# A change to a kernel

A Trainium2 kernel in Tile for eight cores. Each change is traced through the code before it is run; then its result is given, and at the end why.

## The reference

~~~python
import math
import jax, jax.numpy as jnp
from jax import lax
import numpy as np
D_MODEL = 1024
BATCH = 1
SEQ = 1024
DEPTH = 1
CHUNK = 64
HEAD_DIM = 64
D_MIX = D_MODEL
ROPE_THETA = 10000.0
NORM_EPS = 1e-6
SUBLN_EPS = 1e-5
NEG_INF = -1e30
SWA_WIDTH = D_MIX // 2
SWA_HEADS = SWA_WIDTH // HEAD_DIM
SWA_KV_HEADS = 2
SWA_GROUP = SWA_HEADS // SWA_KV_HEADS
SWA_WINDOW = 128
SWA_WINDOW_CHUNKS = SWA_WINDOW // CHUNK
DIFF_WIDTH = D_MIX - SWA_WIDTH
DIFF_HEADS = DIFF_WIDTH // (2 * HEAD_DIM)
Q_BLOCK = 128
Q_A = SWA_HEADS * HEAD_DIM
K_A = SWA_KV_HEADS * HEAD_DIM
V_A = SWA_KV_HEADS * HEAD_DIM
G_A = SWA_WIDTH
Q_B = DIFF_HEADS * 2 * HEAD_DIM
K_B = DIFF_HEADS * 2 * HEAD_DIM
V_B = DIFF_HEADS * 2 * HEAD_DIM
G_B = DIFF_WIDTH
IN_COLS = [Q_A, K_A, V_A, G_A, Q_B, K_B, V_B, G_B]
SPLITS = [int(v) for v in np.cumsum(IN_COLS)[:-1]]
D_IN = int(sum(IN_COLS))
kernel_name = "hymba_swa_sink_diffattn_gated_trunk"
def rmsnorm(x, w, eps):
    xf = x.astype(jnp.float32)
    y = xf * lax.rsqrt(jnp.mean(xf * xf, axis=-1, keepdims=True) + eps)
    return y.astype(x.dtype) * w
def rope_tables(seq, dim):
    inv_freq = 1.0 / (ROPE_THETA ** (jnp.arange(0, dim, 2, dtype=jnp.float32) / dim))
    pos = jnp.arange(seq, dtype=jnp.float32)
    freqs = pos[:, None] * inv_freq[None, :]
    emb = jnp.concatenate([freqs, freqs], axis=-1)
    return jnp.cos(emb), jnp.sin(emb)
def apply_rope(x, cos, sin):
    shape = (cos.shape[0],) + (1,) * (x.ndim - 3) + (cos.shape[1],)
    c, s = cos.reshape(shape), sin.reshape(shape)
    xf = x.astype(jnp.float32)
    x1, x2 = jnp.split(xf, 2, axis=-1)
    rot = jnp.concatenate([-x2, x1], axis=-1)
    return (xf * c + rot * s).astype(x.dtype)
def chunk_band(t, n_chunks):
    parts = []
    for j in range(n_chunks - 1, 0, -1):
        parts.append(jnp.pad(t, ((0, 0), (j, 0), (0, 0), (0, 0), (0, 0)))[:, :-j])
    parts.append(t)
    return jnp.concatenate(parts, axis=2)
def sliding_window_sink_attention(q, k, v, sinks):
    B, S, _, Dh = q.shape
    nc = S // CHUNK
    qc = q.reshape(B, nc, CHUNK, SWA_KV_HEADS, SWA_GROUP, Dh)
    kb = chunk_band(k.reshape(B, nc, CHUNK, SWA_KV_HEADS, Dh), SWA_WINDOW_CHUNKS)
    vb = chunk_band(v.reshape(B, nc, CHUNK, SWA_KV_HEADS, Dh), SWA_WINDOW_CHUNKS)
    s = jnp.einsum('bnqhgd,bnkhd->bnhgqk', qc, kb).astype(jnp.float32) * (Dh ** -0.5)
    band = SWA_WINDOW_CHUNKS * CHUNK
    offset = SWA_WINDOW_CHUNKS - 1 - jnp.arange(band) // CHUNK
    valid = jnp.arange(nc)[:, None] >= offset[None, :]
    s = jnp.where(valid[None, :, None, None, None, :], s, NEG_INF)
    sink = sinks.astype(jnp.float32).reshape(1, 1, SWA_KV_HEADS, SWA_GROUP, 1, 1)
    sink = jnp.broadcast_to(sink, s.shape[:-1] + (1,))
    p = jax.nn.softmax(jnp.concatenate([s, sink], axis=-1), axis=-1)[..., :-1]
    o = jnp.einsum('bnhgqk,bnkhd->bnqhgd', p.astype(v.dtype), vb)
    return o.reshape(B, S, SWA_HEADS * Dh)
def differential_attention(q, k, v, lam, subln_w, lambda_init):
    B, S, H, _, Dh = q.shape
    nb = S // Q_BLOCK
    qb = jnp.moveaxis(q.reshape(B, nb, Q_BLOCK, H, 2, Dh), 1, 0)
    key_chunk = jnp.arange(S) // CHUNK
    scale = Dh ** -0.5
    def block(args):
        i, qi = args
        q_chunk = (i * Q_BLOCK + jnp.arange(Q_BLOCK)) // CHUNK
        allowed = key_chunk[None, :] <= q_chunk[:, None]
        s = jnp.einsum('bqhtd,bkhtd->bhtqk', qi, k).astype(jnp.float32) * scale
        p = jax.nn.softmax(jnp.where(allowed, s, NEG_INF), axis=-1)
        a = p[:, :, 0] - lam * p[:, :, 1]
        return jnp.einsum('bhqk,bkhe->bqhe', a.astype(v.dtype), v)
    out = lax.map(block, (jnp.arange(nb), qb))
    out = jnp.moveaxis(out, 0, 1).reshape(B, S, H, 2 * Dh)
    out = rmsnorm(out, subln_w, SUBLN_EPS) * (1.0 - lambda_init)
    return out.reshape(B, S, H * 2 * Dh)
def setup_float32(seed: int = 0) -> dict:
    key = jax.random.key(0)
    ks = jax.random.split(key, 12)
    f32 = jnp.float32
    x = jax.random.normal(ks[0], (BATCH, SEQ, D_MODEL), f32)
    norm_w = 1.0 + 0.02 * jax.random.normal(ks[1], (DEPTH, D_MODEL), f32)
    w_in = jax.random.normal(ks[2], (DEPTH, D_MODEL, D_IN), f32) * D_MODEL ** -0.5
    sinks = 0.5 * jax.random.normal(ks[3], (DEPTH, SWA_HEADS), f32)
    lambda_q1 = 0.1 * jax.random.normal(ks[4], (DEPTH, HEAD_DIM), f32)
    lambda_k1 = 0.1 * jax.random.normal(ks[5], (DEPTH, HEAD_DIM), f32)
    lambda_q2 = 0.1 * jax.random.normal(ks[6], (DEPTH, HEAD_DIM), f32)
    lambda_k2 = 0.1 * jax.random.normal(ks[7], (DEPTH, HEAD_DIM), f32)
    subln_w = 1.0 + 0.02 * jax.random.normal(ks[8], (DEPTH, 2 * HEAD_DIM), f32)
    w_o = jax.random.normal(ks[9], (DEPTH, D_MIX, D_MODEL), f32) * D_MIX ** -0.5
    final_norm_w = 1.0 + 0.02 * jax.random.normal(ks[10], (D_MODEL,), f32)
    return {"x": x, "norm_w": norm_w, "w_in": w_in, "sinks": sinks,
            "lambda_q1": lambda_q1, "lambda_k1": lambda_k1,
            "lambda_q2": lambda_q2, "lambda_k2": lambda_k2,
            "subln_w": subln_w, "w_o": w_o, "final_norm_w": final_norm_w}
def reference_float32(x, norm_w, w_in, sinks, lambda_q1, lambda_k1, lambda_q2, lambda_k2,
              subln_w, w_o, final_norm_w):
    B, S, _ = x.shape
    cos, sin = rope_tables(S, HEAD_DIM)
    for l in range(DEPTH):
        lambda_init = 0.8 - 0.6 * math.exp(-0.3 * l)
        h = rmsnorm(x, norm_w[l], NORM_EPS)
        proj = jnp.einsum('bsd,de->bse', h, w_in[l])
        q_a, k_a, v_a, g_a, q_b, k_b, v_b, g_b = jnp.split(proj, SPLITS, axis=-1)
        q_a = apply_rope(q_a.reshape(B, S, SWA_HEADS, HEAD_DIM), cos, sin)
        k_a = apply_rope(k_a.reshape(B, S, SWA_KV_HEADS, HEAD_DIM), cos, sin)
        v_a = v_a.reshape(B, S, SWA_KV_HEADS, HEAD_DIM)
        out_a = sliding_window_sink_attention(q_a, k_a, v_a, sinks[l]) * jax.nn.silu(g_a)
        q_b = apply_rope(q_b.reshape(B, S, DIFF_HEADS, 2, HEAD_DIM), cos, sin)
        k_b = apply_rope(k_b.reshape(B, S, DIFF_HEADS, 2, HEAD_DIM), cos, sin)
        v_b = v_b.reshape(B, S, DIFF_HEADS, 2 * HEAD_DIM)
        lam = (jnp.exp(jnp.sum(lambda_q1[l].astype(jnp.float32) * lambda_k1[l].astype(jnp.float32)))
               - jnp.exp(jnp.sum(lambda_q2[l].astype(jnp.float32) * lambda_k2[l].astype(jnp.float32)))
               + lambda_init)
        out_b = differential_attention(q_b, k_b, v_b, lam, subln_w[l], lambda_init) * jax.nn.silu(g_b)
        mix = jnp.concatenate([out_a, out_b], axis=-1)
        x = x + jnp.einsum('bse,ed->bsd', mix, w_o[l])
    return rmsnorm(x, final_norm_w, NORM_EPS)
_drawn_inputs = setup_float32
def setup_float32(seed=0):
    import zlib
    import numpy as np
    out = dict(_drawn_inputs(seed))
    spreads = {}
    factors = {'norm_w': 3.843,
     'sinks': 64.0,
     'lambda_k1': 5.688,
     'lambda_q2': 6.038,
     'subln_w': 25.096,
     'final_norm_w': 8.493}
    for name, (base, spread) in spreads.items():
        noise = np.random.default_rng([zlib.crc32(name.encode()), seed]).standard_normal(out[name].shape)
        drawn = base * np.exp(spread * noise) if base else spread * noise
        out[name] = __import__('jax').numpy.asarray(drawn.astype(out[name].dtype))
    for name, factor in factors.items():
        out[name] = (out[name] * factor).astype(out[name].dtype)
    return out
def setup_inputs():
    return {k: jnp.asarray(v).astype(jnp.bfloat16) for k, v in setup_float32(0).items()}
def reference(**inputs):
    out = reference_float32(**{k: v.astype(jnp.float32) for k, v in inputs.items()})
    return jax.tree.map(lambda v: v.astype(jnp.bfloat16), out)
~~~

## The kernel

This version passes the check below. Parts that the changes do not touch are left out, as marked.

~~~python
import numpy as np
import ml_dtypes
from concourse import mybir
import concourse.bass as bass
from concourse.libnrt import get_dma_mask_from_physical, logical_to_physical_core_id
F32 = mybir.dt.float32
BF = mybir.dt.bfloat16
AF = mybir.ActivationFunctionType
ALU = mybir.AluOpType
AX = mybir.AxisListType
POOL = mybir.EngineType.Pool
G8 = [list(range(8))]
D, S = 1024, 1024
QK, VB, QA, KVA, GG = 0, 512, 768, 1024, 1152
WC = 1664
BANKS = {
    "warmp": 0, "xT0": 1, "xT1": 2, "nwp": 3, "pqk0": 4, "pqk1": 5, "pv0": 6, "pv1": 7, "pqa1": 1, "pkv1": 2, "pqa0": 3, "pkv0": 0,
    "tq0": 1, "tk0": 2, "tq1": 7, "tk1": 6, "pg10": 0, "sa0": 2, "wtr1": 3, "sa7": 7, "sa1": 2, "r0": 6, "wsa1": 3, "wsb1": 1,
    "sb4": 5, "wtr0": 4, "sa4": 7, "sb5": 6, "sa5": 4, "pg00": 7, "wtp1": 3, "r4": 5, "r1": 6, "ta0": 1, "woa1": 3, "wsa0": 0,
    "wsb0": 2, "ov0": 6, "ta1": 1, "pg11": 4, "tb4": 5, "ov1": 1, "ta4": 6, "sa6": 5, "sb6": 3, "ov4": 6, "sb7": 1, "pg01": 5,
    "wtp0": 2, "r6": 0, "woa0": 2, "ta6": 0, "tb6": 4, "r7": 1, "r5": 6, "sa3": 3, "sa2": 7, "ta7": 1, "tb7": 4, "ov6": 6,
    "ta5": 3, "r2": 1, "r3": 7, "tb5": 2, "ov7": 4, "ta2": 1, "ov5": 2, "ta3": 3, "f1t0": 1, "ov2": 4, "f1t1": 7, "f1t2": 2,
    "f1t3": 6, "f2t0": 5, "ov3": 3, "y0": 1, "y3": 6, "fp0": 2, "f2t3": 3, "y2": 4, "f2t2": 3, "y1": 2, "fp3": 3, "f2t1": 3,
    "fp2": 6, "fp1": 4,
}
SQRT = {1, 2, 3}
ON = {
    "qTe0": "ACT", "kTe0": "ACT", "qTe1": "DVE", "kTe1": "DVE", "swx0": "Pool", "pmG1": "Pool", "pmG0": "Pool", "wte1": "DVE",
    "wpe1": "ACT", "wte0": "ACT", "wpe0": "ACT", "Rc7": "DVE", "oo7": "DVE", "Rc6": "ACT", "oo6": "DVE", "Rc5": "ACT",
    "oo5": "DVE", "Rc4": "DVE", "oo4": "ACT", "Rc3": "DVE", "oo3": "DVE", "Rc2": "DVE", "oo2": "DVE", "Rc1": "ACT",
    "oo1": "DVE", "Rc0": "ACT", "oo0": "ACT", "f1c3": "DVE", "f2c3": "ACT", "f1c2": "DVE", "f2c2": "DVE", "f1c1": "ACT",
    "f2c1": "ACT", "f1c0": "DVE", "f2c0": "DVE",
}
def input_shard_spec():
    return {"x": (None, ("core_b", "hbm"), None)}
def _rope_table():
    pos = np.arange(S, dtype=np.float32)
    inv = (1.0 / (np.float32(10000.0) ** (np.arange(0, 64, 2, dtype=np.float32) / np.float32(64)))).astype(np.float32)
    f = pos[:, None] * inv[None, :]
    return np.concatenate([np.cos(f), np.sin(f)], axis=1).astype(np.float32)
def _consts():
    eye = np.eye(128, dtype=np.float32)
    mk = np.zeros((128, 128), np.float32)
    mk[:64, 64:] = -1e30
    return np.concatenate([eye, -eye, mk, mk.T], axis=1).astype(ml_dtypes.bfloat16)
def _halo_mask():
    m = np.zeros((8, 2, 128), np.float32)
    m[0, :, 64:] = -1e30
    m[4, :, 64:] = -1e30
    return m.reshape(8, 256).astype(ml_dtypes.bfloat16)
def kernel(tc, ins, outs):
# ... lines 52 to 56 left out
    with tc.sbuf_pool(name="sb", bufs=1) as sb, tc.sbuf_pool(name="wk", bufs=3) as wk, \
            tc.psum_pool(name="ps", bufs=1) as ps:
        def T(shape, dt, name):
            return sb.tile(shape, dt, name=name)
        banks = [ps.tile([128, 512], F32, name=f"bk{k}") for k in range(8)]
        def bank(name, shape=None, dt=F32):
            shape = shape or [128, 512]
            n = int(np.prod(shape[1:]))
            t = banks[BANKS[name]][:]
            t = (t.bitcast(BF) if dt == BF else t)[:, 0:n]
            return t.rearrange("p (a b) -> p a b", b=shape[2]) if len(shape) == 3 else t
        qk_r = [T([128, 4, 256], BF, f"qk_r{f}") for f in range(2)]
        v_r = T([128, 4, 2, 130], BF, "v_r")
# ... lines 70 to 75 left out
        with tc.collective(replica_groups=G8, shared_outs=shared, sems=14) as cc, tc.manual_schedule():
            sem = list(cc.sems)
            sent, cur = [0] * 128, [0]
            def arms():
                for arm in tc.SwitchCoreId(engines=[POOL], n=128):
                    me, base = arm.logical % 8, arm.logical - arm.logical % 8
                    ph = [logical_to_physical_core_id(base + r, arm.node_id_4) for r in range(8)]
                    def send(r, dst, src, s):
                        mask = get_dma_mask_from_physical(ph[me], ph[r])
                        cc.remote_dma(dst, src, remote_sem=s, local_sem=sem[13], pid=ph[r] % 8, routing_id=arm.pa.rid,
                                      dma_engine_mask=mask)
                        sent[arm.logical] += bin(mask).count("1")
                    cur[0] = arm.logical
                    yield me, me % 4, me // 4, send
# ... lines 90 to 96 left out
            nc.scalar.dma_start(out=nw8[:], in_=ins["norm_w"][0].rearrange("(k p) -> k p", p=128))
            ident, nident, mqk, mkq = (cst[:, j * 128:(j + 1) * 128] for j in range(4))
            pid = nc.sync.partition_id()
            ra = pid % 4
            cb = pid // 4
            wt = T([128, 8, WC], BF, "wt")
            def wload(dst, n, src, k0, k1):
                return ld(out=wt[:, k0:k1, dst:dst + n], in_=w[k0 * 128:k1 * 128, src].rearrange("(k p) c -> p k c", p=128))
# ... lines 105 to 113 left out
            wload(KVA + 64, 64, bass.ds(cb * 64 + 640, 64), 0, 8)
            hmask = T([1, 256], BF, "hmask")
            ld(out=hmask[:], in_=hmask_d[bass.ds(pid, 1), :])
            sinks = T([128, 4], BF, "sinks")
            ld(out=sinks[:], in_=ins["sinks"][0:1, bass.ds(cb * 4, 4)].partition_broadcast(128))
# ... lines 119 to 123 left out
            def late_loads(after):
                g = wload(GG, 256, bass.ds(cb * 256 + 768, 256), 4, 6)
                wload(GG, 256, bass.ds(cb * 256 + 768, 256), 6, 8)
                tc.add_manual_dep(g.ins, after.ins.name, mybir.DependencyInfo(mybir.DependencyClass.Sync, mybir.DependencyReason.DATA), reason="exchange first")
            warm = T([128, 512], BF, "warm")
            nc.vector.memset(warm[:], 0.0)
            mhalf = T([128, 4], F32, "mhalf")
            nc.gpsimd.memset(mhalf[:], -0.5)
# ... lines 132 to 136 left out
            for p in range(4):
                nc.gpsimd.memset(df[p][:, 128:129], (128 * 1e-5) ** 0.5)
            ones = T([1, 64], BF, "ones")
            nc.gpsimd.memset(ones[:], 1.0)
            a2v = T([128, 2, 2, 130], BF, "a2v")
            nc.gpsimd.memset(a2v[:, :, :, 128:130], 1.0)
# ... lines 143 to 150 left out
            def rsq(a, n):
                nc.gpsimd.tensor_tensor(out=a, in0=a, in1=mhalf[:, 0:n], op=ALU.pow)
            def warmup(n):
                p = bank("warmp")
                for _ in range(n):
                    nc.tensor.matmul(p[:], lhsT=warm[:, 0:128], rhs=warm[:], start=True, stop=True)
            warmup(6)
            hT = [T([128, 8, 128], BF, f"hT{f}") for f in range(2)]
            r_o, r2, rt_o, xT = [], [], [], []
            for f in range(2):
                ss = T([128, 1], F32, f"ss{f}")
                r = T([128, 1], F32, f"r{f}")
                junk = wk.tile([128, D], BF, name="junk")
# ... lines 164 to 185 left out
            def rope(p, nh, t):
                pv = p.rearrange("p (h z d) -> p h z d", h=nh, z=2)
                A = wk.tile([128, nh, 2, 32], F32, name=f"ropeA{nh}")
                B = wk.tile([128, nh, 2, 32], F32, name=f"ropeB{nh}")
                nc.vector.tensor_tensor(out=A[:, 0:nh], in0=pv, in1=t[:, 0:32].unsqueeze(1).unsqueeze(1).to_broadcast([128, nh, 2, 32]), op=ALU.mult)
                for z in range(2):
                    s3 = (t[:, 64:96] if z == 0 else t[:, 32:64]).unsqueeze(1).to_broadcast([128, nh, 32])
                    rope_b[0] = nc.vector.tensor_tensor(out=B[:, 0:nh, z, :], in0=pv[:, :, 1 - z, :], in1=s3, op=ALU.mult)
                return A[:].rearrange("p h z d -> p h (z d)"), B[:].rearrange("p h z d -> p h (z d)")
            def proj(out_, f, c0, n, ks=range(8)):
                for k in ks:
                    nc.tensor.matmul(out_, lhsT=hT[f][:, k, :], rhs=wt[:, k, c0:c0 + n], start=(k == 0), stop=(k == 7))
            for f in range(2):
                t = T([128, 2], F32, f"r2_{f}")
                nc.gpsimd.tensor_scalar(out=t[:, 0:1], in0=r_o[f][:], scalar1=0.5, scalar2=None, op0=ALU.mult)
                nc.gpsimd.tensor_scalar(out=t[:, 1:2], in0=r_o[f][:], scalar1=0.4, scalar2=None, op0=ALU.mult)
                r2.append(t)
            m2 = T([128, 4, 32], F32, "m2")
            mt = [wk.tile([128, 32], F32, name="m2t") for _ in range(2)]
            for c in range(2):
                nc.gpsimd.tensor_tensor(out=mt[c][:], in0=ident[:, c * 64:c * 64 + 32], in1=ident[:, c * 64 + 32:c * 64 + 64], op=ALU.add)
            nc.gpsimd.tensor_tensor(out=m2[:], in0=mt[0][:].unsqueeze(1).to_broadcast([128, 4, 32]), in1=mt[1][:].unsqueeze(1).to_broadcast([128, 4, 32]), op=ALU.add)
            pqk = [bank(f"pqk{f}") for f in range(2)]
# ... lines 209 to 214 left out
            for f in range(2):
                A, B = rope(pqk[f][:], 8, rt_o[f])
                qh, ql, kh = (a2q[f][:, :, c:c + 64] for c in (0, 64, 128))
                q_ = nc.vector.tensor_tensor(out=qf[f][:], in0=A[:, 0:4], in1=B[:, 0:4], op=ALU.add)
                if f == 1:
                    tc.add_manual_dep(gg0.ins, rope_b[0].ins.name, mybir.DependencyInfo(mybir.DependencyClass.Sync, mybir.DependencyReason.DATA), reason="pace")
                nc.gpsimd.tensor_tensor(out=kh, in0=A[:, 4:8], in1=B[:, 4:8], op=ALU.add)
                nc.scalar.copy(out=qh, in_=qf[f][:])
                nc.scalar.copy(out=a2q[f][:, :, 193:256], in_=a2q[f][:, :, 129:192])
                last = (nc.gpsimd if f == 0 else nc.vector).tensor_tensor(out=ql[:, :, 1:64], in0=qf[f][:, :, 1:64], in1=qh[:, :, 1:64], op=ALU.subtract)
                for me, a, b, send in arms():
                    for j in range(4):
# ... lines 227 to 246 left out
            def swa_mm(f):
                pqa[f] = bank(f"pqa{f}", [128, 256])
                proj(pqa[f][:], f, QA, 256)
                pkv[f] = bank(f"pkv{f}", [128, 128])
                proj(pkv[f][:], f, KVA, 128)
            def swa_q(f):
                A, B = rope(pqa[f][:], 4, rt_o[f])
                nc.vector.tensor_tensor(out=qa[f][:], in0=A[:, 0:4], in1=B[:, 0:4], op=ALU.add)
            def kvr(f):
                sw[f"ab{f}"] = rope(pkv[f][:, 0:64], 1, rt_o[f])
            def kvv(f):
                nc.scalar.activation(out=kvn[f][:, 64:128], in_=pkv[f][:, 64:128], func=AF.Copy, scale=r_o[f][:])
            def kvx(f):
                A, B = sw[f"ab{f}"]
                sw[f"kx{f}"] = nc.gpsimd.tensor_tensor(out=kvn[f][:, 0:64], in0=A[:, 0], in1=B[:, 0], op=ALU.add)
                if f == 1:
                    for me, a, b, send in arms():
                        send(4 * b + (a + 1) % 4, kvc[0][64:128, :], kvn[1][64:128, :], sem[3])
                    cc.wait_inc(sem[3], 16, acquire=[kvc[0][64:128, :]])
                else:
                    nc.gpsimd.tensor_copy(out=kvc[1][64:128, :], in_=kvn[0][64:128, :])
                return nc.gpsimd.tensor_copy(out=kvc[f][0:64, :], in_=kvn[f][0:64, :])
            def after(d, t):
                tc.add_manual_dep(d.ins, t.ins.name, mybir.DependencyInfo(mybir.DependencyClass.Sync, mybir.DependencyReason.DATA), reason="pace")
            def load_wo(h, t):
                for k in range(4 * h, 4 * h + 4, 2):
                    d = ld(out=wot[:, k:k + 2, :], in_=wo[k * 128:(k + 2) * 128, :].rearrange("(k p) c -> p k c", p=128))
                    if k == 4 * h:
                        after(d, t)
# ... lines 276 to 286 left out
            def keep_warm(k, n):
                for _ in range(n):
                    nc.tensor.matmul(banks[k][:, 0:128], lhsT=warm[:, 0:128], rhs=warm[:, 0:128], start=True, stop=True)
            OPS = {}
            def evac(name, out, in_, scale=None):
                if ON[name] == "ACT":
                    if scale is None:
                        return nc.scalar.copy(out=out, in_=in_)
                    return nc.scalar.activation(out=out, in_=in_, func=AF.Copy, scale=scale)
                eng = nc.vector if ON[name] == "DVE" else nc.gpsimd
                if scale is None:
                    return eng.tensor_copy(out=out, in_=in_)
                return eng.tensor_scalar(out=out, in0=in_, scalar1=scale, scalar2=None, op0=ALU.mult)
            def op(fn, *args):
                OPS[fn.__name__.rstrip("_") + "".join(str(a) for a in args)] = lambda: fn(*args)
            qT = [T([128, 4, 128], BF, f"qT{f}") for f in range(2)]
            kT = T([128, 4, 2, 128], BF, "kT")
            kTf = kT[:].rearrange("p a f b -> p (a f b)")
            oos = [T([128, 128], BF, f"oo{i}") for i in range(8)]
            v = {}
            def tq(f):
                v[f"tq{f}"] = t = bank(f"tq{f}", [128, 4, 128], BF)
                for i in range(4):
                    nc.tensor.transpose(t[:, i, :], qk_r[f][:, i, 0:128], ident)
            def tk(f):
                v[f"tk{f}"] = t = bank(f"tk{f}", [128, 4, 128], BF)
                for i in range(4):
                    nc.tensor.transpose(t[:, i, :], qk_r[f][:, i, 128:256], ident)
            def qTe(f):
                evac(f"qTe{f}", qT[f][:], v[f"tq{f}"][:])
            def kTe(f):
                evac(f"kTe{f}", kT[:, :, f, :], v[f"tk{f}"][:])
            def S_(h, i):
                n = (i + 1) * 128
                c = 0 if h == "a" else 512
                e = min(n, c + 512)
                v[f"S{h}{i}"] = s_ = bank(f"s{h}{i}")
                nc.tensor.matmul(s_[:, 0:e - c], lhsT=qT[i % 2][:, i // 2, :], rhs=kTf[:, c:e], start=True, stop=(e != n))
                if e == n:
                    nc.tensor.matmul(s_[:, n - 128 - c:n - c], lhsT=mkq, rhs=ident, start=False, stop=True)
            mxs = {i: T([128, 1], BF, f"mx{i}") for i in range(8)}
            mx2 = {i: T([128, 2], F32, f"mx2_{i}") for i in range(4, 8)}
            def M_(h, i):
                n = min((i + 1) * 128 - (512 if h == "b" else 0), 512)
                nc.vector.reduce_max(out=(mxs[i][:] if i < 4 else mx2[i][:, (h == "b"):(h == "b") + 1]), in_=v[f"S{h}{i}"][:, 0:n], axis=AX.X)
            def Mx(i):
                nc.vector.tensor_tensor(out=mxs[i][:], in0=mx2[i][:, 0:1], in1=mx2[i][:, 1:2], op=ALU.max)
            def R(i):
                v[f"R{i}"] = t = bank(f"r{i}", [128, 128])
                nc.tensor.matmul(t[:], lhsT=mxs[i][:].to_broadcast([128, 128]), rhs=nident, start=True, stop=True)
            def Rc(i):
                evac(f"Rc{i}", qT[i % 2][64:65, i // 2, :], v[f"R{i}"][64:65, :])
            pts = {}
            def T_(h, i):
                if i not in pts:
                    pts[i] = T([128, i + 1, 128], BF, f"pt{i}")
                c = 0 if h == "a" else 4
                m = min(4, i + 1 - c)
                v[f"T{h}{i}"] = st = bank(f"t{h}{i}")
                for j in range(c, c + m):
                    o = st[:, (j - c) * 128:(j - c + 1) * 128]
                    nc.tensor.matmul(o, lhsT=kT[:, j // 2, j % 2, :], rhs=qT[i % 2][:, i // 2, :], start=True, stop=(j != i))
                    if j == i:
                        nc.tensor.matmul(o, lhsT=mqk, rhs=ident, start=False, stop=True)
            def E_(h, i):
                c = 0 if h == "a" else 4
                m = min(4, i + 1 - c)
                nc.scalar.activation(out=pts[i][:, c:c + m, :].rearrange("p a b -> p (a b)"), in_=v[f"T{h}{i}"][:, 0:m * 128], func=AF.Exp, scale=0.125)
            def V(i):
                v[f"V{i}"] = ov = bank(f"ov{i}", [128, 130])
                for j in range(i + 1):
                    nc.tensor.matmul(ov[:, 0:129], lhsT=pts[i][:, j, :], rhs=v_r[:, j // 2, j % 2, 0:129], start=(j == 0), stop=(j == i))
            rcs = T([128, 8], F32, "rcs")
            def rc(i):
                nc.vector.reciprocal(out=rcs[:, i:i + 1], in_=v[f"V{i}"][:, 128:129])
            def oo(i):
                evac(f"oo{i}", oos[i][:], v[f"V{i}"][:, 0:128], rcs[:, i:i + 1])
            osent = set()
            def os(i):
                p = i // 2
                for me, a, b, send in arms():
                    g = 2 * b + a // 2
                    for k in range(4):
                        send((i % 2) * 4 + k, ob[p][g * 32:(g + 1) * 32, a % 2, :], oos[i][k * 32:(k + 1) * 32, :], sem[5 + p])
                osent.add(i)
                if i ^ 1 in osent:
                    cc.wait_inc(sem[5 + p], 4 * 16 + 4 * 8, acquire=[ob[p][:]])
            for f in range(2):
                for fn in (tq, tk, qTe, kTe):
                    op(fn, f)
            for i in range(8):
                for h in ("a", "b")[:1 + (i > 3)]:
                    for fn in (S_, M_, T_, E_):
                        op(fn, h, i)
                for fn in (R, Rc, V, rc, oo, os) + ((Mx,) if i > 3 else ()):
                    op(fn, i)
            us = [T([128, 2, 256], F32, f"u{f}") for f in range(2)]
            ths = [T([128, 2, 256], F32, f"th{f}") for f in range(2)]
            pmo = [T([128, 2, 256], BF, f"pmo{f}") for f in range(2)]
            def pg(f, c, k):
                if k == 0:
                    v[f"pg{f}{c}"] = bank(f"pg{f}{c}", [128, 256])
                proj(v[f"pg{f}{c}"][:], f, GG + 256 * c, 256, (2 * k, 2 * k + 1))
            def th(f, c):
                nc.scalar.activation(out=ths[f][:, c, :], in_=v[f"pg{f}{c}"][:], func=AF.Tanh, scale=r2[f][:, 0:1])
            def u(f, c):
                nc.vector.scalar_tensor_tensor(out=us[f][:, c, :], in0=ths[f][:, c, :], scalar=1.0, in1=v[f"pg{f}{c}"][:], op0=ALU.add, op1=ALU.mult)
            def pmG(f):
                evac(f"pmG{f}", pmo[f][:, :, 128:256], us[f][:, 1, :].rearrange("p (h d) -> p h d", h=2), r2[f][:, 1:2])
            for f in range(2):
                for c in range(2):
# ... lines 398 to 406 left out
            def swq(f):
                sw[f"q{f}"] = rope(pqa[f][:], 4, rt_o[f])
            def swx(f):
                A, B = sw[f"q{f}"]
                (nc.vector if ON["swx0"] == "DVE" else nc.gpsimd).tensor_tensor(out=qa[f][:], in0=A[:, 0:4], in1=B[:, 0:4], op=ALU.add)
            def wtr(f):
                v[f"wtr{f}"] = t = bank(f"wtr{f}", [128, 4, 128], BF)
                for j in range(2):
                    nc.tensor.transpose(t[:, j, :], qa[f][:, 2 * j:2 * j + 2, :].rearrange("p z d -> p (z d)"), ident)
                for j, s_ in ((1, kvn[f]), (0, kvc[f])):
                    for z in range(2):
                        nc.tensor.transpose(t[z * 64:(z + 1) * 64, 2 + j, :], s_[:, 0:64], ident)
            def wte(f):
                evac(f"wte{f}", qkaT[f][:], v[f"wtr{f}"][:])
            def wsca(f):
                v[f"sz{f}0"] = bank(f"wsa{f}", [128, 2, 128])
            def wsc(f):
                qkT = qkaT[f]
                v[f"sz{f}1"] = bank(f"wsb{f}", [128, 2, 128])
                if f == 0:
                    for z in range(2):
                        nc.tensor.matmul(v[f"sz{f}{z}"][0:64].rearrange("p a b -> p (a b)"), lhsT=ones[:], rhs=hmask[:], start=True, stop=False)
                for j in range(2):
                    for z in range(2):
                        for c in range(2):
                            pr = slice(z * 64, z * 64 + 64)
                            masked = f == 0 and c == 0
                            nc.tensor.matmul(v[f"sz{f}{z}"][c * 64:(c + 1) * 64, j, :], lhsT=qkT[pr, j, c * 64:(c + 1) * 64],
                                             rhs=qkT[pr, 2 + c, :], start=not masked, stop=(not masked or j == 1))
            def wmx(f):
                for z in range(2):
                    nc.vector.reduce_max(out=m4[f][:].rearrange("p (j z) -> p z j", z=2)[:, z], in_=v[f"sz{f}{z}"][:], axis=AX.X)
            def wnb(f):
                nc.vector.tensor_tensor(out=m4[f][:], in0=m4[f][:], in1=sk8[:], op=ALU.max)
                nc.vector.tensor_scalar(out=nb[f][:], in0=m4[f][:], scalar1=-0.125, scalar2=None, op0=ALU.mult)
            def wes(f):
                nc.gpsimd.tensor_tensor(out=es[f][:], in0=sk32[:], in1=nb[f][:], op=ALU.add)
            def wex(f):
                for h in range(4):
                    nc.scalar.activation(out=pas[f][:, h, :], in_=v[f"sz{f}{h % 2}"][:, h // 2, :], func=AF.Exp, scale=0.125, bias=nb[f][:, h:h + 1])
            def wee(f):
                nc.scalar.activation(out=es[f][:], in_=es[f][:], func=AF.Exp)
            def wtp(f):
                v[f"wtp{f}"] = t = bank(f"wtp{f}", [128, 4, 128], BF)
                for h in range(4):
                    nc.tensor.transpose(t[:, h, :], pas[f][:, h, :], ident)
            def wpe(f):
                evac(f"wpe{f}", paT[f][:], v[f"wtp{f}"][:])
            def woa(f):
                v[f"oa{f}"] = oa = bank(f"woa{f}", [128, 4, 65])
                for h in range(4):
                    for c in range(2):
                        nc.tensor.matmul(oa[c * 64:(c + 1) * 64, h, :], lhsT=paT[f][:, h, c * 64:(c + 1) * 64],
                                         rhs=(kvc, kvn)[c][f][:, 64:129], start=True, stop=True)
            def wrs(f):
                nc.vector.tensor_tensor(out=rs[f][:], in0=v[f"oa{f}"][:, :, 64], in1=es[f][:], op=ALU.add)
                nc.vector.reciprocal(out=rs[f][:], in_=rs[f][:])
                nc.vector.tensor_scalar(out=rs[f][:], in0=rs[f][:], scalar1=r2[f][:, 0:1], scalar2=None, op0=ALU.mult)
            def wur(f):
                uv = us[f][:, 0, :].rearrange("p (h d) -> p h d", h=4)
                nc.gpsimd.tensor_tensor(out=uv, in0=uv, in1=rs[f][:].unsqueeze(2).to_broadcast([128, 4, 64]), op=ALU.mult)
            def wpm(f):
                nc.vector.tensor_tensor(out=pmo[f][:, :, 0:128].rearrange("p z (h d) -> p z h d", h=2), in0=v[f"oa{f}"].rearrange("p (z h) d -> p z h d", z=2)[:, :, :, 0:64],
                                        in1=us[f][:, 0, :].rearrange("p (z h d) -> p z h d", z=2, h=2), op=ALU.mult)
            wsent = set()
            def wsend(f):
                for me, a, b, send in arms():
                    for k in range(4):
                        for z in range(2):
                            g = 2 * b + z
                            send(4 * f + k, pm[a][g * 32:(g + 1) * 32, :], pmo[f][k * 32:(k + 1) * 32, z, :], sem[4])
                wsent.add(f)
                if len(wsent) == 2:
                    cc.wait_inc(sem[4], 4 * 96, acquire=[t[:] for t in pm + xr])
            op(swq, 0)
            op(swx, 0)
            for fn in (kvr, kvv, kvx):
                op(fn, 0)
            for f in range(2):
                for fn in (wtr, wte, wsca, wsc, wmx, wnb, wes, wex, wee, wtp, wpe, woa, wrs, wur, wpm, wsend):
                    op(fn, f)
            nlam = T([128, 1], F32, "nlam")
            lp = T([128, 2, 64], F32, "lp")
            ls = T([128, 2], F32, "ls")
            subf = T([128, 1], F32, "subf")
            def lam1():
                nc.gpsimd.tensor_copy(out=subf[:], in_=subw[:])
                nc.gpsimd.tensor_tensor(out=lp[:], in0=lamt[:, 0:2, :], in1=lamt[:, 2:4, :], op=ALU.mult)
            def lam2():
                nc.vector.reduce_sum(out=ls[:], in_=lp[:], axis=AX.X)
            def lam2e():
                nc.scalar.activation(out=ls[:], in_=ls[:], func=AF.Exp)
            def lam3():
                nc.gpsimd.tensor_tensor(out=nlam[:], in0=ls[:, 1:2], in1=ls[:, 0:1], op=ALU.subtract)
                nc.gpsimd.tensor_scalar(out=nlam[:], in0=nlam[:], scalar1=-0.2, scalar2=None, op0=ALU.add)
            for fn in (lam1, lam2, lam2e, lam3):
                op(fn)
            yos = [T([128, 256], BF, f"yo{p}") for p in range(4)]
            mT = [T([128, 2, 128], BF, f"mT{p}") for p in range(4)]
# ... lines 506 to 509 left out
            def ymm(p, j, last):
                for g in range(4):
                    for q in range(4):
                        nc.tensor.matmul(v[f"y{p}"][q * 32:(q + 1) * 32, :], lhsT=mT[p][:, j, g * 32:(g + 1) * 32],
                                         rhs=wot[:, 4 * j + g, q * 256:(q + 1) * 256], start=False, stop=(last and g == 3))
            def f1t(p):
                v[f"tma{p}"] = t = bank(f"f1t{p}", [128, 128], BF)
                nc.tensor.transpose(t[:], pm[p][:, 0:128], ident)
            def f1c(p):
                evac(f"f1c{p}", mT[p][:, 0, :], v[f"tma{p}"][:])
            def f1y(p):
                v[f"y{p}"] = bank(f"y{p}", [128, 256])
                for q in range(4):
                    nc.tensor.matmul(v[f"y{p}"][q * 32:(q + 1) * 32, :], lhsT=ident[:, q * 32:(q + 1) * 32], rhs=xr[p][:], start=True, stop=False)
                ymm(p, 0, False)
            def f2d(p):
                nc.vector.scalar_tensor_tensor(out=df[p][:, 0:128], in0=ob[p][:, 1, :], scalar=nlam[:], in1=ob[p][:, 0, :], op0=ALU.mult, op1=ALU.add)
            def f2s(p):
                junk = wk.tile([128, 129], BF, name="junk4")
                nc.scalar.activation(out=junk[:], in_=df[p][:], func=AF.Square, scale=128.0 ** -0.5, accum_out=s2[:, p:p + 1])
            def sqw():
                nc.scalar.activation(out=one[:], in_=one[:], func=AF.Sqrt)
            def f2r(p):
                if p in SQRT:
                    nc.scalar.activation(out=s2[:, p:p + 1], in_=s2[:, p:p + 1], func=AF.Sqrt)
                else:
                    rsq(s2[:, p:p + 1], 1)
            def f2i(p):
                nc.vector.reciprocal(out=s2[:, p:p + 1], in_=s2[:, p:p + 1])
            def f3i(p):
                nc.vector.reciprocal(out=fr[:, p:p + 1], in_=fr[:, p:p + 1])
            def f2m(p):
                nc.vector.scalar_tensor_tensor(out=mb[p][:], in0=df[p][:, 0:128], scalar=s2[:, p:p + 1], in1=pm[p][:, 128:256], op0=ALU.mult, op1=ALU.mult)
            def f2t(p):
                v[f"tmb{p}"] = t = bank(f"f2t{p}", [128, 128], BF)
                nc.tensor.transpose(t[:], mb[p][:], ident)
            def f2c(p):
                evac(f"f2c{p}", mT[p][:, 1, :], v[f"tmb{p}"][:], subf[:])
            def f2y(p):
                ymm(p, 1, True)
            def f3s(p):
                junk = wk.tile([128, 256], BF, name="junk5")
                nc.scalar.activation(out=junk[:], in_=v[f"y{p}"][:], func=AF.Square, accum_out=fs[:, p:p + 1])
            def f3p(p):
                v[f"fp{p}"] = t = bank(f"fp{p}", [128, 1])
                nc.tensor.matmul(t[:], lhsT=m2[:].rearrange("p q r -> p (q r)"), rhs=fs[:, p:p + 1], start=True, stop=True)
            def f3r(p):
                nc.vector.tensor_scalar(out=fr[:, p:p + 1], in0=v[f"fp{p}"][:], scalar1=1.0 / D, scalar2=1e-6, op0=ALU.mult, op1=ALU.add)
            def f3q(p):
                if p in SQRT:
                    nc.scalar.activation(out=fr[:, p:p + 1], in_=v[f"fp{p}"][:], func=AF.Sqrt, scale=1.0 / D, bias=eps6[:])
                else:
                    rsq(fr[:, p:p + 1], 1)
            def f3y(p):
                nc.vector.scalar_tensor_tensor(out=yos[p][:], in0=v[f"y{p}"][:], scalar=fr[:, p:p + 1], in1=fnw[:], op0=ALU.mult, op1=ALU.mult)
            esent = set()
            def f3e(p):
                esent.add(p)
                for me, a, b, send in arms():
                    send(0, ev[p][:, me, :], yos[p][:], sem[9 + p])
                    if len(esent) == 4:
                        cc.wait_inc(sem[13], sent[cur[0]], acquire_for_writing=[t[:] for t in a2q + [a2v, kvn[1]] + xo + pmo + oos + yos], block_collective=True)
                    if me == 0:
                        cc.wait_inc(sem[9 + p], 96, acquire=[ev[p][:]])
                for q in range(4):
                    ld(out=out[p * 256:(p + 1) * 256, q * 256:(q + 1) * 256].rearrange("(r s) c -> s r c", r=8), in_=ev[p][q * 32:(q + 1) * 32])
            op(sqw)
            for p in range(4):
                for fn in (f1t, f1c, f1y, f2d, f2s, f2r, f2i, f2m, f2t, f2c, f2y, f3s, f3p, f3r, f3q, f3i, f3y, f3e):
                    op(fn, p)
            load_wo(1, halo)
            for q in range(4):
                ld(out=fnw[q * 32:(q + 1) * 32, :], in_=ins["final_norm_w"][:].unsqueeze(0)[:, q * 256:(q + 1) * 256].partition_broadcast(32))
            ORDER = (
                "tq0 kvv0 kvr0 tk0 qTe0 tq1 swq0 tk1 kvx0 kTe0 pg100 pg101 kTe1 swx0 Sa0 qTe1 wtr1 Ma0 Sa7 wte1 Sa1 R0 Ma7 wsca1 wsc1 Rc0 Sb4 wtr0 "
                "wmx1 Sa4 wte0 Sb5 wnb1 pg102 Ma4 wes1 wex1 Sa5 pg103 Ma1 lam1 pg000 Mb5 pg001 wee1 lam2 th10 wtp1 Mb4 pg002 lam2e Mx4 u10 wpe1 pg003 "
                "lam3 Ma5 R4 R1 Ta0 th00 woa1 Ea0 wsca0 wsc0 Rc1 wrs1 V0 Ta1 u00 pg110 wur1 Rc4 Ea1 pg111 rc0 wmx0 Tb4 oo0 pg112 Eb4 V1 os0 Ta4 wpm1 "
                "Sa6 rc1 wnb0 Ea4 pg113 oo1 wes0 Sb6 Ma6 wex0 os1 V4 Mb6 Sb7 pg010 rc4 th11 Mx6 Mb7 wtp0 oo4 R6 pg011 wpe0 u11 os4 pg012 f2d0 pg013 "
                "Rc6 pmG1 Mx7 wee0 Mx5 woa0 f2s0 Ta6 wrs0 th01 Tb6 wsend1 Ea6 R7 R5 u01 Sa3 f2r0 Eb6 Rc7 Sa2 Ma3 Rc5 wur0 Ta7 Tb7 Ma2 Ea7 pmG0 V6 wpm0 "
                "Eb7 Ta5 rc6 R2 R3 oo6 wsend0 Tb5 Ea5 V7 Rc3 Rc2 os6 Eb5 Ta2 rc7 oo7 V5 Ea2 Ta3 os7 rc5 oo5 f1t0 Ea3 V2 f2m0 f1t1 os5 f1t2 f1t3 rc2 "
                "f1c0 f2t0 sqw V3 f2c0 oo2 f1y0 rc3 f2d3 os2 f1c3 f2y0 oo3 f2s3 f2d2 f1y3 f2r3 os3 f1c2 f3s0 f2i3 f2m3 f2s2 f3p0 f2r2 f2t3 f1c1 f1y2 "
                "f3r0 f2c3 f2i2 f2m2 f3q0 f2y3 f2d1 f3y0 f2s1 f2t2 f1y1 f3s3 f2c2 f3e0 f2r1 f2i1 f3p3 f2m1 f2y2 f3q3 f3i3 f3y3 f2t1 dm1_4 f3s2 f2c1 "
                "f3e3 f3p2 f2y1 f3q2 f3i2 dm1_6 f3y2 f3s1 f3e2 f3p1 f3q1 f3i1 f3y1 f3e1"
            )
            for name in ORDER.split():
                if name.startswith("dm"):
                    keep_warm(*(int(z) for z in name[2:].split("_")))
                else:
                    OPS[name]()
~~~

## The check

Each version is built for the chip and then run in the instruction-level simulator with its race detector on. The run must end, and the outputs must be finite and agree with the reference within bounds. A version can fail by a data race, a semaphore race, a deadlock, NaN or inf, wrong values, a read of memory that it has not written, or a refusal by the build. The simulator fills memory that was never written with NaN and refuses most reads of bytes that still belong to an earlier tile. Tile gives a tile its slot at its first write; tiles of one tag take their slots in the order in which the code first writes them, while other ready work may be reordered; a deadlock over slots is found when the kernel is built.

## Change 1, to the kernel above

~~~diff
--- before.py
+++ after.py
@@ -16,12 +16,12 @@
 BANKS = {
     "warmp": 0, "xT0": 1, "xT1": 2, "nwp": 3, "pqk0": 4, "pqk1": 5, "pv0": 6, "pv1": 7, "pqa1": 1, "pkv1": 2, "pqa0": 3, "pkv0": 0,
     "tq0": 1, "tk0": 2, "tq1": 7, "tk1": 6, "pg10": 0, "sa0": 2, "wtr1": 3, "sa7": 7, "sa1": 2, "r0": 6, "wsa1": 3, "wsb1": 1,
-    "sb4": 5, "wtr0": 4, "sa4": 7, "sb5": 6, "sa5": 4, "pg00": 7, "wtp1": 3, "r4": 5, "r1": 6, "ta0": 1, "woa1": 3, "wsa0": 0,
-    "wsb0": 2, "ov0": 6, "ta1": 1, "pg11": 4, "tb4": 5, "ov1": 1, "ta4": 6, "sa6": 5, "sb6": 3, "ov4": 6, "sb7": 1, "pg01": 5,
-    "wtp0": 2, "r6": 0, "woa0": 2, "ta6": 0, "tb6": 4, "r7": 1, "r5": 6, "sa3": 3, "sa2": 7, "ta7": 1, "tb7": 4, "ov6": 6,
-    "ta5": 3, "r2": 1, "r3": 7, "tb5": 2, "ov7": 4, "ta2": 1, "ov5": 2, "ta3": 3, "f1t0": 1, "ov2": 4, "f1t1": 7, "f1t2": 2,
-    "f1t3": 6, "f2t0": 5, "ov3": 3, "y0": 1, "y3": 6, "fp0": 2, "f2t3": 3, "y2": 4, "f2t2": 3, "y1": 2, "fp3": 3, "f2t1": 3,
-    "fp2": 6, "fp1": 4,
+    "sb4": 5, "wtr0": 4, "sa4": 7, "sb5": 6, "sa5": 4, "pg00": 7, "wtp1": 3, "r4": 5, "r1": 6, "ta0": 1, "wsa0": 0, "woa1": 3,
+    "wsb0": 2, "tb4": 6, "ta1": 5, "ov0": 1, "ta4": 4, "pg11": 6, "ov1": 1, "sa6": 5, "ov4": 3, "sb6": 1, "sb7": 4, "wtp0": 2,
+    "pg01": 0, "r6": 1, "woa0": 4, "ta6": 1, "tb6": 2, "sa3": 6, "r7": 3, "r5": 5, "sa2": 1, "ta7": 3, "tb7": 5, "ta5": 2,
+    "r3": 6, "ov6": 7, "r2": 0, "tb5": 3, "ta3": 6, "ta2": 0, "ov7": 6, "ov5": 4, "ov3": 0, "ov2": 6, "f1t0": 4, "f1t1": 6,
+    "f1t2": 3, "f1t3": 7, "f2t0": 0, "y0": 4, "y1": 0, "y3": 3, "fp0": 7, "f2t3": 6, "f2t2": 5, "y2": 2, "f2t1": 4, "fp3": 5,
+    "fp2": 6, "fp1": 2,
 }
 SQRT = {1, 2, 3}
 ON = {
@@ -345,13 +345,13 @@
                 v[f"T{h}{i}"] = st = bank(f"t{h}{i}")
                 for j in range(c, c + m):
                     o = st[:, (j - c) * 128:(j - c + 1) * 128]
-                    nc.tensor.matmul(o, lhsT=kT[:, j // 2, j % 2, :], rhs=qT[i % 2][:, i // 2, :], start=True, stop=(j != i))
-                    if j == i:
-                        nc.tensor.matmul(o, lhsT=mqk, rhs=ident, start=False, stop=True)
+                    nc.tensor.matmul(o, lhsT=kT[:, j // 2, j % 2, :], rhs=qT[i % 2][:, i // 2, :], start=True, stop=True)
             def E_(h, i):
                 c = 0 if h == "a" else 4
                 m = min(4, i + 1 - c)
                 nc.scalar.activation(out=pts[i][:, c:c + m, :].rearrange("p a b -> p (a b)"), in_=v[f"T{h}{i}"][:, 0:m * 128], func=AF.Exp, scale=0.125)
+            def K(i):
+                nc.gpsimd.affine_select(out=pts[i][:, i, :], in_=pts[i][:, i, :], pattern=[[1, 128]], compare_op=ALU.is_ge, fill=0.0, base=0, channel_multiplier=-1)
             def V(i):
                 v[f"V{i}"] = ov = bank(f"ov{i}", [128, 130])
                 for j in range(i + 1):
@@ -378,7 +378,7 @@
                 for h in ("a", "b")[:1 + (i > 3)]:
                     for fn in (S_, M_, T_, E_):
                         op(fn, h, i)
-                for fn in (R, Rc, V, rc, oo, os) + ((Mx,) if i > 3 else ()):
+                for fn in (R, Rc, K, V, rc, oo, os) + ((Mx,) if i > 3 else ()):
                     op(fn, i)
             us = [T([128, 2, 256], F32, f"u{f}") for f in range(2)]
             ths = [T([128, 2, 256], F32, f"th{f}") for f in range(2)]
@@ -583,13 +583,13 @@
             ORDER = (
                 "tq0 kvv0 kvr0 tk0 qTe0 tq1 swq0 tk1 kvx0 kTe0 pg100 pg101 kTe1 swx0 Sa0 qTe1 wtr1 Ma0 Sa7 wte1 Sa1 R0 Ma7 wsca1 wsc1 Rc0 Sb4 wtr0 "
                 "wmx1 Sa4 wte0 Sb5 wnb1 pg102 Ma4 wes1 wex1 Sa5 pg103 Ma1 lam1 pg000 Mb5 pg001 wee1 lam2 th10 wtp1 Mb4 pg002 lam2e Mx4 u10 wpe1 pg003 "
-                "lam3 Ma5 R4 R1 Ta0 th00 woa1 Ea0 wsca0 wsc0 Rc1 wrs1 V0 Ta1 u00 pg110 wur1 Rc4 Ea1 pg111 rc0 wmx0 Tb4 oo0 pg112 Eb4 V1 os0 Ta4 wpm1 "
-                "Sa6 rc1 wnb0 Ea4 pg113 oo1 wes0 Sb6 Ma6 wex0 os1 V4 Mb6 Sb7 pg010 rc4 th11 Mx6 Mb7 wtp0 oo4 R6 pg011 wpe0 u11 os4 pg012 f2d0 pg013 "
-                "Rc6 pmG1 Mx7 wee0 Mx5 woa0 f2s0 Ta6 wrs0 th01 Tb6 wsend1 Ea6 R7 R5 u01 Sa3 f2r0 Eb6 Rc7 Sa2 Ma3 Rc5 wur0 Ta7 Tb7 Ma2 Ea7 pmG0 V6 wpm0 "
-                "Eb7 Ta5 rc6 R2 R3 oo6 wsend0 Tb5 Ea5 V7 Rc3 Rc2 os6 Eb5 Ta2 rc7 oo7 V5 Ea2 Ta3 os7 rc5 oo5 f1t0 Ea3 V2 f2m0 f1t1 os5 f1t2 f1t3 rc2 "
-                "f1c0 f2t0 sqw V3 f2c0 oo2 f1y0 rc3 f2d3 os2 f1c3 f2y0 oo3 f2s3 f2d2 f1y3 f2r3 os3 f1c2 f3s0 f2i3 f2m3 f2s2 f3p0 f2r2 f2t3 f1c1 f1y2 "
-                "f3r0 f2c3 f2i2 f2m2 f3q0 f2y3 f2d1 f3y0 f2s1 f2t2 f1y1 f3s3 f2c2 f3e0 f2r1 f2i1 f3p3 f2m1 f2y2 f3q3 f3i3 f3y3 f2t1 dm1_4 f3s2 f2c1 "
-                "f3e3 f3p2 f2y1 f3q2 f3i2 dm1_6 f3y2 f3s1 f3e2 f3p1 f3q1 f3i1 f3y1 f3e1"
+                "lam3 Ma5 R4 R1 Ta0 th00 wsca0 woa1 Ea0 Rc4 wsc0 Rc1 wrs1 K0 Tb4 Ta1 u00 Eb4 V0 wur1 Ta4 Ea1 rc0 pg110 wmx0 oo0 pg111 K1 Ea4 pg112 os0 "
+                "wpm1 V1 Sa6 wnb0 K4 rc1 pg113 oo1 wex0 wes0 V4 Ma6 os1 Sb6 Sb7 rc4 Mb6 oo4 wtp0 th11 pg010 Mx6 os4 Mb7 wpe0 R6 pg011 pg012 Rc6 f2d0 "
+                "wee0 woa0 u11 f2s0 Ta6 wrs0 Tb6 pmG1 pg013 Ea6 Mx7 Mx5 Sa3 Eb6 R7 R5 wsend1 Sa2 Rc7 Rc5 Ma3 th01 f2r0 Ta7 Tb7 Ma2 K6 Ea7 Ta5 wur0 R3 "
+                "u01 V6 Ea5 Rc3 pmG0 R2 Eb7 Tb5 Ta3 rc6 oo6 dm1_7 Eb5 wpm0 K7 Ea3 Rc2 K5 Ta2 K3 V7 Ea2 wsend0 V5 sqw rc7 K2 oo7 V3 rc5 os6 oo5 V2 os7 "
+                "rc3 dm1_6 rc2 os5 oo2 oo3 f1t0 os2 f1t1 f2m0 f1t2 f1t3 f1c1 f1c0 os3 f2t0 f1c3 f1y0 f2c0 f2d3 f2d2 f2y0 f2s3 f1c2 f2r3 f2s2 f1y1 f2i3 "
+                "f3s0 f2m3 f2d1 f2r2 f1y3 f2i2 f2s1 f2m2 f2r1 f3p0 f2t3 f2t2 f3r0 f1y2 f2c3 f2c2 f3q0 f2i1 f2m1 f2y3 f3y0 f2y2 f3s3 f3e0 f2t1 f3s2 "
+                "f3p3 dm1_2 f3q3 f2c1 f3p2 f3i3 f3y3 f3q2 f2y1 f3i2 f3y2 f3e3 dm1_6 f3s1 f3e2 f3p1 f3q1 f3i1 f3y1 f3e1"
             )
             for name in ORDER.split():
                 if name.startswith("dm"):
~~~

### Trace

1. The diff, hunk by hunk.
   - `BANKS`: new bank numbers for names such as `tb4` (4 to 5 becomes 6), `ta1`, `ov0` to `ov7`, `f1t*`, `y*`, `fp*`. All are views of the eight 2 KiB PSUM tiles `bk0` to `bk7`.
   - `T_`: the matmul `lhsT=mqk, rhs=ident` on the diagonal block is removed, and the score matmul always has `stop=True`.
   - New `K(i)`: a Pool `affine_select` in place on `pts[i][:, i, :]`, a BF tile [128, 128] in SBUF.
   - The op table gains `K0` to `K7`.
   - `ORDER` is rewritten, with `K` names and other `dm` entries.
   No tile, pool tag or semaphore is added.

2. Correction to step 1: `tb4` moves from 5 to 6. The bank question is whether any name overwrites a bank before the last reader of its previous holder in the new `ORDER`. Bank 5: `r4` is read by `Rc4`, which precedes `Ta1`; `ta1` is read by `Ea1`, which precedes `Sa6`; `sa6` is read by `Ma6` before `R5`; `Rc5` precedes `Tb7`. Bank 6: `Rc1` precedes `Tb4`; `Eb4` precedes `pg110`; `th11` and `u11` precede `Sa3`; `Ma3` precedes `R3`; `Rc3` precedes `Ta3`; `Ea3` precedes `V7`; `rc7 oo7` precede `V2`. Bank 1: `Ea0` precedes `V0`, `oo0` precedes `V1`, `oo1` precedes `Sb6`, `Mb6` precedes `R6`, `Rc6` precedes `Ta6`, `Ea6` precedes `Sa2`, and `Ma2` is its last reader.

3. More banks. Bank 4: `Ma5` precedes `Ta4`, `Ea4` precedes `Sb7`, `Mb7` precedes `woa0`, and `wpm0` precedes `V5`. Bank 3: `wpm1` precedes `V4`, `oo4` precedes `R7`, `Rc7` precedes `Ta7`, `Ea7` precedes `Tb5`. Bank 0: `wex0` precedes `pg010`, `u01` precedes `R2`, `Rc2` precedes `Ta2`, `Ea2` precedes `V3`, `oo3` precedes `f2t0`. Bank 2: `wex0` precedes `wtp0`, `wpe0` precedes `Tb6`, `Eb6` precedes `Ta5`. These hand-overs keep their readers ahead of the next writer.

4. Does a `dm` entry zero a live bank? `dm1_6` could be taken as bank 6, which holds `ov2` between `V2` and `oo2`. The code is `keep_warm(*(int(z) for z in name[2:].split("_")))` with `def keep_warm(k, n)`, so `k` is 1 and `n` is 6. The bank is 1. `dm1_7`, `dm1_6` and `dm1_2` all come after `Ma2`, and no later name is on bank 1. The question closes on the argument order.

5. Is each `K(i)` placed between the exp that writes its slot and the `V(i)` that reads it? For i below 4 the diagonal is written by `E_("a", i)`: `Ea0 ... K0 ... V0`, `Ea1 ... K1 ... V1`, `Ea3 ... K3 ... V3`, `Ea2 ... K2 ... V2`. For i from 4 the diagonal slot lies in the `b` part (`c = 4`, `m = i - 3`): `Eb4 ... K4 ... V4`, `Eb6 ... K6 ... V6`, `Eb7 ... K7 ... V7`, `Eb5 ... K5 ... V5`. The bytes exist before each read, and Tile tracks the dependency through the `pts[i]` tile.

6. Is `K` legal on its engine? Its operands are SBUF BF tiles. The Trainium skill's PSUM page forbids GpSimd any PSUM operand, and `pts` is not in PSUM. `K` takes one input and one output at the same address, and each partition stays on its own core, so the warning about different Q7 cores reading each other's output does not bite.

7. Pool neighbours: could `K` wait behind a receive that itself needs `K`? Pool carries `os1`, whose `cc.wait_inc(sem[5 + p], 4 * 16 + 4 * 8, ...)` needs peers' `os0` on cores 0 to 3 and peers' `os1` on cores 4 to 7. Every core runs the same `ORDER`, and each sends before it waits; `V0` and `V1` need only `K0` and `K1`, both earlier in the order. The same holds for `os7` (`K6`, `K7` before), `os5`, and `os3`. `wsend1` precedes `wsend0`, and the wait is issued in the second. No cycle appears.

8. What did the removed matmul compute? `_consts` builds `mk[:64, 64:] = -1e30`, and `mqk` is column block 2, so it is `mk`. A matmul is `lhsT.T @ rhs`, so the result added to `o` is `mk.T`: -1e30 at partitions 64 to 127 and columns 0 to 63. In `T_` the partition is the key (`lhsT=kT`) and the column the query (`rhs=qT`). The old rule therefore dropped exactly the keys of the second 64-chunk for queries of the first. This is the reference's `key_chunk[None, :] <= q_chunk[:, None]` with `CHUNK = 64`.

9. What does `K` keep? `pattern=[[1, 128]]`, `base=0`, `channel_multiplier=-1`, `is_ge` give the test x - p >= 0, with x the query column and p the key partition.
   - x = 0: only p = 0 is kept; the reference allows p = 0 to 63.
   - x = 30: p = 0 to 30 kept; the reference allows 0 to 63, so 33 keys become 0.0.
   - x = 63: p = 0 to 63 kept, which agrees.
   - x = 64: p = 0 to 64 kept; the reference allows 0 to 127.
   - x = 127: all kept, which agrees.
   Every query except the last of each chunk loses allowed keys. The count lost is 2 * (64 * 63 / 2) = 4032 entries per diagonal block, in all eight blocks.

10. Does anything restore these entries? `V(i)` is the only consumer, with `lhsT=pts[i][:, j, :]` for j = 0 to i; the diagonal is j = i, after `K(i)`. Column 128 of `v_r` feeds the denominator read by `rc`, so numerator and denominator both omit the keys and the softmax is renormalised over a token-causal set. For i = 0, query 0 attends to key 0 alone instead of 64 keys. The error reaches `oos`, `ob`, `df` and the output.

11. Does the lost mask or the smaller set give inf or NaN? `S_` still masks its maximum with `mkq`, so unmasked future entries may exceed the maximum before `K` replaces them by 0.0. A denominator of 0 would need key 0's score to sit about 87 or more below the row maximum after the 0.125 scale. With `norm_w` scaled by 3.843, q and k entries are near 4, and the scaled scores spread near 15, so gaps of about 40 are typical. That ending is possible but unlikely.

12. Weighing: bank reuse, exp-before-`K` order and Pool waits trace clean. The triangular select against a chunk mask is certain on every schedule. The run should end with finite outputs that differ from the reference in the differential half; an inf from an empty row is a distant second.

Verdict before the run: it gives wrong values (chance of passing: 3 in 100).

### Result

The version gave wrong values.

~~~text
AssertionError: relative error 4.222442e-01 > 2e-2
assert 0.42224417901218103 < 0.02
~~~

## Trying a fix

Steps 8 to 10 hold the fault. The relative error 4.222442e-01 against the bound 2e-2 matches `channel_multiplier=-1` in `K`, which zeroes within-chunk keys. The repair must zero only partitions 64 to 127 at columns 0 to 63 of each diagonal block.

~~~diff
--- before.py
+++ after.py
@@ -352,5 +352,5 @@
                 nc.scalar.activation(out=pts[i][:, c:c + m, :].rearrange("p a b -> p (a b)"), in_=v[f"T{h}{i}"][:, 0:m * 128], func=AF.Exp, scale=0.125)
             def K(i):
-                nc.gpsimd.affine_select(out=pts[i][:, i, :], in_=pts[i][:, i, :], pattern=[[1, 128]], compare_op=ALU.is_ge, fill=0.0, base=0, channel_multiplier=-1)
+                nc.gpsimd.memset(pts[i][64:128, i, 0:64], 0.0)
             def V(i):
                 v[f"V{i}"] = ov = bank(f"ov{i}", [128, 130])
~~~

The memset covers exactly the block that `mqk` masked, still after the exp and on Pool, so all 4032 lost entries per block return while future keys stay out. Tile orders it after `E_` and before `V` through `pts[i]`. The new risk is a half-partition write starting at 64, which is aligned and has no Pool consumer. A bank slip hidden by the large error is possible, but the new order traces clean. Chance of passing: 93 in 100.

The patched version passed the check.

The run confirms that zeroing partitions 64 to 127 at columns 0 to 63 is enough under the simulator; the patched version was not run on a chip. It cures the fault. `T_` stays without its mask matmul and Pool still masks after the exp; only the `affine_select` form is given up. The passing run also tested the new banks and `ORDER`, but only together with this line. No other printed line carries the slip.

## Why change 1 failed

The rule that decides the case is the reference's `key_chunk[None, :] <= q_chunk[:, None]` with `CHUNK = 64`: inside a diagonal block the only forbidden pairs are second-chunk keys with first-chunk queries. Before the change, the `mqk` matmul in `T_` enforced exactly that.

A chip would be harmed too, since the fault is arithmetic and independent of the schedule; the failing version was not run on one.

The trace in hindsight. The forecast was right. Steps 8 and 9 decided it, one deriving the quadrant that `mk` masks, the other running the select by hand; 33 lost keys at x = 30 and 4032 per block recount correctly.

Step 1 is false at "`tb4` (4 to 5 becomes 6)": the old bank is 5, so the number moves from 5 to 6, as step 2 says. Its list of new bank numbers also takes in `ov1` and `fp2`, which keep banks 1 and 6; nothing in the verdict rests on that. Step 7 is false where it treats the receive as a wait in Pool's stream ("each sends before it waits"): `cc.wait_inc` in `os` has no `block_collective=True`, so it executes nothing and holds no engine; later accesses of `ob[p]` wait for the count. A later `K` can still stand behind such an access (`f2r0`, ahead of `K6`, needs `ob[0]` through `f2s0` and `f2d0`), but the peers' `os0` and `os1` come earlier in the order, so the step's finding of no cycle stands.

Step 11's score spread is an estimate; the message, a finite relative error, settles that doubt. The patched version lacks the risk of a row emptied by `K`, since its memset leaves every allowed key.

To carry over. When a mask added by matmul is replaced by a select or fill after the exp, evaluate both on a few (partition, column) pairs, including pairs inside one chunk, and compare the kept set with the reference's rule.
